# A change to a kernel

A Trainium2 kernel in Tile. Each change is traced through the code before it is run; then its result is given, and at the end why.

## The inputs

From the reference program:

~~~python
D_MODEL = 1024
BATCH = 1
SEQ = 512
DEPTH = 2
N_A_LAYERS = DEPTH // 2
N_B_LAYERS = DEPTH - N_A_LAYERS
SSM_GROUP = 16
SSM_GROUPS = D_MODEL // SSM_GROUP
SSM_STATE = 64
DT_MIN = 1e-3
DT_MAX = 1e-1
HEAD_DIM = 64
N_HEADS = D_MODEL // HEAD_DIM
DILATED_BRANCHES = ((128, 1), (512, 4), (2048, 16))
N_BRANCHES = len(DILATED_BRANCHES)
BRANCH_WIDTH = N_HEADS * HEAD_DIM
Q_WIDTH = N_BRANCHES * BRANCH_WIDTH
D_FF = 4 * D_MODEL
BLOCK = 128
EPS = 1e-6
NEG = -1e30
kernel_name = "yoco_s5_dilated_attn_hybrid"
_drawn_inputs = setup_inputs
def setup_inputs(seed: int = 0) -> dict:
    key = jax.random.key(seed)
    ks = jax.random.split(key, 24)
    f32 = jnp.float32
    def nrm(k, shape, std):
        return jax.random.normal(k, shape, f32) * std
    n_idx = jnp.arange(SSM_STATE, dtype=f32)
    gp = (N_A_LAYERS, SSM_GROUPS, SSM_STATE)
    return {
        "x": nrm(ks[0], (BATCH, SEQ, D_MODEL), 1.0),
        "c": nrm(ks[1], (BATCH, D_MODEL), 1.0),
        "ln_g": 1.0 + nrm(ks[2], (DEPTH, 2, D_MODEL), 0.02),
        "ada_w": nrm(ks[3], (DEPTH, 2, D_MODEL, 3 * D_MODEL), 0.5 * D_MODEL ** -0.5),
        "ada_b": nrm(ks[4], (DEPTH, 2, 3 * D_MODEL), 0.02),
        "ssm_lam_re": -0.5 + nrm(ks[5], gp, 0.01),
        "ssm_lam_im": math.pi * n_idx + nrm(ks[6], gp, 0.01),
        "ssm_log_dt": jax.random.uniform(ks[7], (N_A_LAYERS, SSM_GROUPS), f32, math.log(DT_MIN), math.log(DT_MAX)),
        "ssm_b_re": nrm(ks[8], gp + (SSM_GROUP,), (2 * SSM_GROUP) ** -0.5),
        "ssm_b_im": nrm(ks[9], gp + (SSM_GROUP,), (2 * SSM_GROUP) ** -0.5),
        "ssm_c_re": nrm(ks[10], (N_A_LAYERS, SSM_GROUPS, SSM_GROUP, SSM_STATE), 0.5),
        "ssm_c_im": nrm(ks[11], (N_A_LAYERS, SSM_GROUPS, SSM_GROUP, SSM_STATE), 0.5),
        "ssm_d": nrm(ks[12], (N_A_LAYERS, D_MODEL), 1.0),
        "ssm_w_glu": nrm(ks[13], (N_A_LAYERS, D_MODEL, 2 * D_MODEL), D_MODEL ** -0.5),
        "kv_g": 1.0 + nrm(ks[14], (D_MODEL,), 0.02),
        "kv_ada_w": nrm(ks[15], (D_MODEL, 2 * D_MODEL), 0.5 * D_MODEL ** -0.5),
        "kv_ada_b": nrm(ks[16], (2 * D_MODEL,), 0.02),
        "w_kv": nrm(ks[17], (D_MODEL, 2 * Q_WIDTH), D_MODEL ** -0.5),
        "attn_w_q": nrm(ks[18], (N_B_LAYERS, D_MODEL, Q_WIDTH), D_MODEL ** -0.5),
        "attn_w_o": nrm(ks[19], (N_B_LAYERS, BRANCH_WIDTH, D_MODEL), BRANCH_WIDTH ** -0.5),
        "mlp_w1": nrm(ks[20], (DEPTH, D_MODEL, D_FF), D_MODEL ** -0.5),
        "mlp_w2": nrm(ks[21], (DEPTH, D_FF, D_MODEL), D_FF ** -0.5),
        "final_g": 1.0 + nrm(ks[22], (D_MODEL,), 0.02),
    }
def setup_inputs(seed=0):
    import zlib
    import numpy as np
    out = dict(_drawn_inputs(seed))
    spreads = {}
    factors = {'ln_g': 4.254, 'ssm_lam_re': 8.0, 'kv_g': 8.0, 'kv_ada_b': 8.0, 'final_g': 2.835}
    for name, (base, spread) in spreads.items():
        noise = np.random.default_rng([zlib.crc32(name.encode()), seed]).standard_normal(out[name].shape)
        drawn = base * np.exp(spread * noise) if base else spread * noise
        out[name] = __import__('jax').numpy.asarray(drawn.astype(out[name].dtype))
    for name, factor in factors.items():
        out[name] = (out[name] * factor).astype(out[name].dtype)
    return out
~~~

## The kernel

This version passes the check below. Parts that the changes do not touch are left out, as marked.

~~~python
import math
from contextlib import ExitStack, contextmanager
import concourse.bass as bass
import concourse.tile as tile
from concourse import mybir
from concourse._compat import with_exitstack
F32 = mybir.dt.float32
F32R = mybir.dt.float32r
AF = mybir.ActivationFunctionType
ALU = mybir.AluOpType
P = 128
D = 1024
KT = D // P
T = 512
FF = 4 * D
L = 8
NC = T // L
GI = 32
EPS = 1e-6
MAGIC = 1.5 * 2.0 ** 23
TWO_PI_1 = 6.28125
TWO_PI_2 = 0.0019350051879882812
# ... lines 23 to 25 left out
TWO_PI = 6.283185
NEG = -1e30
C_ID = 0
C_ONE = 128
C_SWAP = 256
C_DK = 384
C_SG = 416
C_REP = 418
C_MSK = 546
C_BLK = 562
C_MOD = 566
C_IOTA = 598
C_N = 662
HALF = [slice(0, T // 2), slice(T // 2, T)]
M_W = [64 * (qb + 1) + (256 if qb else 128) for qb in range(4)]
def _constants():
# ... lines 42 to 64 left out
    for qb in range(4):
# ... lines 66 to 71 left out
        parts = [m2, m3, dist >= 0] + ([dist + P <= P] if qb else [])
        ms.append(np.where(np.concatenate(parts, 1), 0.0, NEG).astype(np.float32))
    return {"cst": c, "msk": np.concatenate(ms, 1)}
class Trunk:
    def __init__(self, ctx, tc, a, out):
        self.tc, self.nc, self.a, self.out = tc, tc.nc, a, out
        self.dbg = {}
        self.sb = ctx.enter_context(tc.tile_pool(name="sb", bufs=1))
        self.ps = ctx.enter_context(tc.tile_pool(name="ps", bufs=1, space=bass.MemoryType.PSUM))
        self.dram = ctx.enter_context(tc.tile_pool(name="dr", bufs=1, space=bass.MemoryType.DRAM))
        self.n = 0
    def t(self, shape, tag, bufs=1, dt=F32):
        self.n += 1
        return self.sb.tile(shape, dt, name=f"{tag}_{self.n}", tag=tag, bufs=bufs)
    def w(self, shape, dt=F32):
        return self.t(shape, "W", 13, dt)
    def hid(self, shape, dt=F32):
        return self.t(shape, "hid", 4, dt)
    def mm_ps(self):
        self.n += 1
        return self.ps.tile([P, 512], F32, name=f"mm{self.n}", tag="mm", bufs=4)
    def aux_ps(self):
        self.n += 1
        return self.ps.tile([P, 512], F32, name=f"aux{self.n}", tag="aux", bufs=4)
    def setup(self):
        nc, a = self.nc, self.a
        self.cst = self.t([P, C_N], "cst")
        nc.sync.dma_start(self.cst, a["cst"])
        self.ident = self.cst[:, C_ID:C_ID + P]
        self.ones = self.cst[:, C_ONE:C_ONE + P]
# ... lines 102 to 106 left out
        crow = self.t([KT, P], "vnat0")
        nc.sync.dma_start(crow, a["c"][0].rearrange("(k p) -> k p", p=P))
        pt = self.aux_ps()
        nc.tensor.transpose(pt[:, 0:KT], crow, self.ident[0:KT, 0:KT])
# ... lines 111 to 115 left out
        nc.vector.tensor_tensor(self.cs, pt[:, 0:KT], ex, ALU.mult)
        self.cb = self.t([P, KT, 32], "aacc")
        nc.gpsimd.tensor_copy(self.cb, self.cs.unsqueeze(2).broadcast_to([P, KT, 32]))
    def vectors_load(self):
        nc, a = self.nc, self.a
        rows = [("ln_g", a["ln_g"].rearrange("l n (k p) -> (l n k) p", p=P), 32),
                ("kv_g", a["kv_g"].rearrange("(k p) -> k p", p=P), 8),
                ("final_g", a["final_g"].rearrange("(k p) -> k p", p=P), 8),
                ("kv_b", a["kv_ada_b"].rearrange("(k p) -> k p", p=P), 16),
                ("ada_b", a["ada_b"].rearrange("l n (k p) -> (l n k) p", p=P), 96)]
        self.vec_rows = []
        for gi, grp in enumerate((rows[:4], rows[4:])):
            n = sum(r[2] for r in grp)
            nat = self.t([n, P], f"vnat{gi}")
            o = 0
            for _, ap, m in grp:
                nc.sync.dma_start(nat[o:o + m], ap)
                o += m
            self.vec_rows.append((grp, n, nat))
    def vectors(self):
        nc = self.nc
        self.vec = {}
        for gi, (grp, n, nat) in enumerate(self.vec_rows):
            pt = self.aux_ps()
            nc.tensor.transpose(pt[:, 0:n], nat, self.ident[0:n, 0:n])
            col = self.t([P, n], f"vcol{gi}")
            nc.scalar.copy(col, pt[:, 0:n])
            o = 0
            for name, _, m in grp:
                self.vec[name] = col[:, o:o + m]
                o += m
    def load_x(self):
        nc, a = self.nc, self.a
        xn = [self.hid([P, 4, 512]) for _ in range(2)]
        xv = a["x"][0].rearrange("(c i l) (s f) -> i s c l f", i=2, l=4, s=2)
        for i in range(2):
            for s in range(2):
                nc.sync.dma_start(xn[i][s * 64:(s + 1) * 64], xv[i, s])
        self.x_nat = xn
        self.h = [self.t([P, T], f"h{k}") for k in range(KT)]
    def norm_x(self):
        nc = self.nc
        xn = self.x_nat
        ss = self.t([P, L], "ss")
        junk = self.t([P, 512], "sqs")
        for l in range(L):
            nc.scalar.activation(junk, xn[l // 4][:, l % 4], AF.Square, accum_out=ss[:, l:l + 1])
        pt = self.aux_ps()
        nc.tensor.matmul(pt[:, 0:L], self.swap, ss, start=True, stop=True)
        self.rs = self.t([P, L], "rs")
        nc.scalar.activation(self.rs, pt[:, 0:L], AF.Sqrt, bias=self.eps, scale=1.0 / D)
        self.xg = [None] * 2
    def scale_x(self, hf):
        self.xg[hf] = self.w([P, 16, L, 16])
        for l in range(L):
            self.nc.scalar.activation(self.xg[hf][:, :, l], self.x_nat[l // 4][:, l % 4, hf * 256:(hf + 1) * 256]
                                      .rearrange("p (g c) -> p g c", c=16), AF.Identity, scale=self.rs[:, l:l + 1])
    def transpose_x(self, fts):
        nc = self.nc
        for ft in fts:
            for hb in range(2):
                pt = self.mm_ps().rearrange("p (r s c) -> p r s c", r=4, s=2)
                for r in range(4):
                    nc.tensor.transpose(pt[:, r], self.x_nat[hb][:, r, ft * P:(ft + 1) * P], self.ident)
                for s in range(2):
                    hv = self.h[ft + 4 * s].rearrange("p (c l) -> p l c", l=L)
                    nc.scalar.copy(hv[:, hb * 4:hb * 4 + 4], pt[:, :, s, :])
    def skip(self):
        nc = self.nc
        pt = self.aux_ps()
        nc.tensor.transpose(pt[0:32, 0:64], self.dn.rearrange("g e c -> g (e c)"), self.ident[0:64, 0:64])
        self.dT = self.t([32, 64], "dT")
        nc.scalar.copy(self.dT, pt[0:32, 0:64])
    def spread_vectors(self):
        nc = self.nc
        m = self.t([P, 3, KT], "ada0")
        nc.scalar.copy(m[:, 0:2].rearrange("p i k -> p (i k)"), self.vec["ada_b"][:, 0:16])
        nc.scalar.copy(m[:, 2], self.vec["ln_g"][:, 0:8])
        po = self.aux_ps()
        for j in range(8):
            nc.tensor.matmul(po[0:32, j * 24:(j + 1) * 24], self.cst[:, C_ID + j * 16:C_ID + (j + 2) * 16],
                             m.rearrange("p i k -> p (i k)"), start=True, stop=True)
        self.spread = self.t([32, 3, 4, 2, 8], "lam")
        for i in range(3):
            nc.scalar.copy(self.spread[:, i].rearrange("p f s j -> p j s f"),
                                  po[0:32, 0:192].rearrange("p (j i s f) -> p i j s f", i=3, j=8, s=2)[:, i])
    def ada_load(self, fts, tags):
        nc = self.nc
        w = self.a["ada_w"][0, 0].rearrange("(k p) (i s n) -> p k i s n", p=P, i=3, s=2)[:, :, 0:2, :,
                                                                                    fts[0] * P:(fts[-1] + 1) * P]
        n = len(fts) * P
        kk = 4 if n == P else 1
        tiles = []
        for j in range(KT // kk):
            if tags[j] is None:
                t = self.w([P, kk, 2, 2, n])
            else:
                t = self.t([P, kk, 2, 2, n], f"uz{tags[j]}")
            for k in range(kk):
                nc.sync.dma_start(t[:, k], w[:, j * kk + k])
                tiles.append(t[:, k])
        return tiles
    def ada_dot(self, pa, tiles, ks):
        nc = self.nc
        n = tiles[0].shape[-1]
        for k in ks:
            for j in range(4):
                nc.tensor.matmul(pa[j * 32:(j + 1) * 32, 0:n], self.cb[:, k], tiles[k][:, j // 2, j % 2],
                                 start=(k == 0), stop=(k == KT - 1), tile_position=(0, j * 32))
    def ada_first(self, fts, pa):
        nc = self.nc
        nf = len(fts)
        ng = nf * 8
        msk = self.cst[:, C_MSK:C_MSK + 16].unsqueeze(1).broadcast_to([P, ng, 16])
        sel = self.t([P, ng, 16], "vnat1" if nf == 1 else "sqs")
        nc.vector.tensor_tensor(sel, pa[:, 0:ng * 16].rearrange("p (g c) -> p g c", c=16), msk, ALU.mult)
        red = self.t([P, ng], f"red{nf}")
        nc.vector.tensor_reduce(red, sel, mybir.AxisListType.X, ALU.add)
        rep = self.cst[:, C_REP:C_REP + P]
        pm = self.aux_ps()
        sp = self.spread[:, :, fts[0]:fts[-1] + 1].rearrange("p i f s j -> p i (f s j)")
        for i in range(3):
            nc.tensor.matmul(pm[:, i * ng * 2:(i + 1) * ng * 2], rep[0:32], sp[:, i], start=(i == 0), stop=False)
        blk = self.cst[:, C_BLK:C_BLK + 4].rearrange("p (i s) -> p i s", i=2)
        rb = self.t([P, 2, nf, 2, 8], f"redb{nf}")
        for i in range(2):
            nc.vector.tensor_tensor(rb[:, i], red.rearrange("p (f g) -> p f g", f=nf).unsqueeze(2)
                                    .broadcast_to([P, nf, 2, 8]),
                                    blk[:, i].unsqueeze(1).unsqueeze(3).broadcast_to([P, nf, 2, 8]), ALU.mult)
        nc.tensor.matmul(pm[:, 0:ng * 4], rep, rb.rearrange("p i f s g -> p (i f s g)"), start=False, stop=True)
        m = self.t([P, 3, nf, 2, 8], f"mod{nf}")
        for i, ft in enumerate(fts):
            self.mod[ft] = m[:, :, i]
        def finish():
            nc.vector.tensor_copy(m.rearrange("p i f s g -> p (i f s g)"), pm[:, 0:ng * 6])
            nc.vector.scalar_tensor_tensor(m[:, 1], m[:, 1], 1.0, m[:, 2], ALU.add, ALU.mult)
        return finish
    def ssm_in_tr(self, ft):
        nc = self.nc
        self.unit[ft] = self.unit[ft] or {}
        self.unit[ft]["ups"] = []
        xg = self.xg[ft // 2]
        for hb in range(2):
            pt = self.mm_ps().rearrange("p (g x) -> p g x", g=4)
            for j in range(4):
                g = ft % 2 * 8 + hb * 4 + j
                nc.tensor.transpose(pt[:, j], xg[:, g].rearrange("p l c -> p (l c)"), self.ident)
            self.unit[ft]["ups"].append(pt)
    def ssm_in(self, ft, hbs):
        nc = self.nc
        u = self.unit[ft]
        ut = u["uu"][:, 0]
        for hb in hbs:
            pt = u["ups"][hb]
            if hb and ft > 1:
                for j in range(4):
                    for s in range(2):
                        sh, g = [self.mod[ft][:, i, s, 4 + j:5 + j] for i in range(2)]
                        cs = slice(s * NC, (s + 1) * NC)
                        nc.scalar.activation(ut[:, 4 + j, cs], pt[:, j, cs], AF.Identity, scale=g, bias=sh)
                continue
            sh, g = [self.mod[ft][:, i, :, hb * 4:hb * 4 + 4].rearrange("p s g -> p g s")
                     .unsqueeze(3).broadcast_to([P, 4, 2, NC]) for i in range(2)]
            uv = ut[:, hb * 4:hb * 4 + 4].rearrange("p g (s c) -> p g s c", s=2)
            nc.vector.tensor_tensor(uv, pt.rearrange("p g (s c) -> p g s c", s=2), g, ALU.mult)
            nc.vector.tensor_tensor(uv, uv, sh, ALU.add)
    def cmul(self, eng, outr, outi, ar, ai, br, bi, t1, t2):
        eng.tensor_tensor(outr, ar, br, ALU.mult)
        eng.tensor_tensor(t1, ai, bi, ALU.mult)
        eng.tensor_tensor(outi, ar, bi, ALU.mult)
        eng.tensor_tensor(t2, ai, br, ALU.mult)
        eng.tensor_tensor(outr, outr, t1, ALU.subtract)
        eng.tensor_tensor(outi, outi, t2, ALU.add)
    def pinned(self, *only):
        @contextmanager
        def cm():
            start = self.here()
            yield
            self.pin(start, *only)
        return cm()
    def here(self):
        return len(self.nc.cur_bb.bb.instructions)
    def pin(self, start, *only):
        nc = self.nc
        last = {}
        engines = [e.engine for e in only or (nc.tensor, nc.scalar, nc.vector, nc.gpsimd)]
        for i in nc.cur_bb.bb.instructions[start:]:
            if i.engine not in engines:
                continue
            if i.engine in last:
                self.after(i, last[i.engine])
            last[i.engine] = i
    def ssm_params(self):
        nc, a = self.nc, self.a
        v = nc.vector
        G = 64
        ld = self.t([G, 1], "ld")
        nc.sync.dma_start(ld, a["ssm_log_dt"][0].unsqueeze(1))
        lam = self.t([G, 2, G], "lam")
        nc.sync.dma_start(lam[:, 0], a["ssm_lam_re"][0])
        nc.sync.dma_start(lam[:, 1], a["ssm_lam_im"][0])
        lre, lim = lam[:, 0], lam[:, 1]
        bn = self.t([G, 2, 1024], "uz1")
        cn = self.t([G, 16, 2, G], "uz2")
        for i, nm in enumerate(("re", "im")):
            nc.sync.dma_start(bn[:, i], a["ssm_b_" + nm][0].rearrange("g n c -> g (n c)"))
        for i, nm in enumerate(("re", "im")):
            nc.sync.dma_start(cn[:, :, i], a["ssm_c_" + nm][0])
        dn = self.t([G, 2, 16], "dn")
        for e in range(2):
            nc.sync.dma_start(dn[:, e], a["ssm_d"][0].rearrange("(g c) -> g c", c=16))
        self.load_x()
        bz = self.t([P, 2, 528], "bz")
# ... lines 329 to 340 left out
        def two(y):
            return y.unsqueeze(1).broadcast_to([G, 2, G])
# ... lines 343 to 378 left out
        for vw, o, sgn in ((bn.rearrange("g i (n c) -> g c (i n)", c=16), bc[0], ((1, 1), (-1, 1))),
                           (cn.rearrange("g c i n -> g c (i n)"), bc[1], ((1, -1), (1, 1)))):
            for hb in range(2):
# ... lines 382 to 385 left out
                for j in range(2):
                    ov = o[:, j, :, hb * 8:hb * 8 + 8]
                    if j == 0 and sgn[j] == (1, 1):
                        nc.scalar.copy(ov, pv)
                        continue
                    for i in range(2):
                        od, pd = ov[i * 64:i * 64 + 64], pv[(i ^ j) * 64:(i ^ j) * 64 + 64]
# ... lines 393 to 398 left out
    def ssm_powers(self):
        nc = self.nc
        v = nc.vector
        pool = nc.gpsimd
        G = 64
        q, qx = self.q, self.qx
        pt = self.aux_ps().rearrange("p (i g) -> p i g", g=G)
        for i in range(6):
            nc.tensor.transpose(pt[:, i], q[:, i].rearrange("g s n -> g (s n)"), self.ident[0:G, 0:G])
        pw = self.w([P, 4, 8, G])
        pwr, pwi, pcr, pci = [pw[:, i] for i in range(4)]
        t1, t2, t3, t4 = [qx[:, 16 + 4 * i:20 + 4 * i] for i in range(4)]
        v.tensor_copy(pwr[:, 0], pt[:, 0])
        v.tensor_copy(pwi[:, 0], pt[:, 1])
        pc0 = pw[:, 0:2, 7]
        v.tensor_copy(pc0, pt[:, 4:6])
        rq = self.t([P, 2, GI], "rq")
        for s in range(2):
            rows = slice(s * 64, s * 64 + 64)
            v.tensor_copy(rq[rows], pt[rows, 2:4, s * GI:(s + 1) * GI])
        self.y8, self.r8 = rq[:, 0], rq[:, 1]
        self.cmul(v, pcr[:, 7], pci[:, 7], pc0[:, 0], pc0[:, 1], pwr[:, 0], pwi[:, 0], t3[:, 0], t4[:, 0])
        n = 1
        while n < 8:
            br = pwr[:, n - 1:n].broadcast_to([P, n, G])
            bi = pwi[:, n - 1:n].broadcast_to([P, n, G])
            lo, hi = slice(8 - 2 * n, 8 - n), slice(8 - n, 8)
            self.cmul(v, pcr[:, lo], pci[:, lo], pcr[:, hi], pci[:, hi], br, bi, t3[:, 0:n], t4[:, 0:n])
            m = min(n, 7 - n)
            self.cmul(pool, pwr[:, n:n + m], pwi[:, n:n + m], pwr[:, 0:m], pwi[:, 0:m], br[:, 0:m], bi[:, 0:m],
                      t1[:, 0:m], t2[:, 0:m])
            n *= 2
        self.pw = (pwr, pwi, pcr, pci, pc0[:, 0], pc0[:, 1])
    def ssm_turns(self):
        v = self.nc.vector
        er = self.hid([P, GI, NC])
        ei = self.hid([P, GI, NC])
        self.rot = (er, ei)
        c = self.cst[:, C_IOTA:C_IOTA + NC].unsqueeze(1).broadcast_to([P, GI, NC])
        v.tensor_tensor(er, c, self.y8.unsqueeze(2).broadcast_to([P, GI, NC]), ALU.mult)
        v.tensor_scalar(ei, er, MAGIC, None, ALU.add)
        v.scalar_tensor_tensor(er, ei, MAGIC, er, ALU.subtract, ALU.subtract)
    def ssm_rotation(self):
        act = self.nc.scalar.activation
        er, ei = self.rot
        act(ei, er, AF.Sin, scale=-TWO_PI)
        act(er, er, AF.Abs)
        act(er, er, AF.Sin, scale=-TWO_PI, bias=self.half_pi)
    def pw4(self, i, ft, s, n):
        g = s * GI + ft * 8
        return self.pw[i][:, 0:n, g:g + 8].rearrange("p l g -> p g l").unsqueeze(3).broadcast_to([P, 8, n, 16])
    def ch4(self, x, i, ft, s, n):
        g = s * GI + ft * 8
        return x[:, i, g:g + 8].unsqueeze(2).broadcast_to([P, 8, n, 16])
    def ssm_p_tiles(self, ft):
        u = self.unit[ft] = self.unit[ft] or {}
        u["pp"] = self.w([P, 16, 8, 16])
        u["zs"] = self.w([P, 4, 8, NC])
    def ssm_p(self, ft, s, eng, eng2=None):
        u = self.unit[ft]
        tz = u["zs"][:, 2 * s:2 * s + 2].rearrange("p i g c -> p (i g c)").rearrange("p (g l c) -> p g l c", g=8, c=16)
        for eng, g in ((eng, slice(0, 5)), (eng2, slice(5, 8))) if eng2 else ((eng, slice(0, 8)),):
            pp, tp = u["pp"][:, s * 8 + g.start:s * 8 + g.stop], tz[:, g]
            pr, pi, b1, b2 = [x[:, g] for x in (self.pw4(2, ft, s, 8), self.pw4(3, ft, s, 8),
                                               self.ch4(self.bT, 0, ft, s, 8), self.ch4(self.bT, 1, ft, s, 8))]
            eng.tensor_tensor(pp, pr, b1, ALU.mult)
            eng.tensor_tensor(tp, pi, b2, ALU.mult)
            eng.tensor_tensor(pp, pp, tp, ALU.add)
    def ssm_p_tr(self, ft, s):
        nc = self.nc
        u = self.unit[ft]
        if s == 0:
            u["pT"] = self.w([P, 16, P])
        for hb in (2 * s, 2 * s + 1):
            pt = self.aux_ps().rearrange("p (g x) -> p g x", g=4)
            for j in range(4):
                nc.tensor.transpose(pt[:, j], u["pp"][:, hb * 4 + j].rearrange("p l c -> p (l c)"), self.ident)
            nc.scalar.copy(u["pT"][:, hb * 4:hb * 4 + 4], pt)
    def ssm_q(self, ft, eng):
        nc = self.nc
        u = self.unit[ft] = self.unit[ft] or {}
        u["uu"] = (self.w if ft < 2 else self.hid)([P, 2, 8, P])
        q = u["q"] = self.t([P, 16, 8, 16], f"uz{(ft + 1) % 4}")
        fl = u["uu"][:, 1].rearrange("p g x -> p (g x)")
        for s in range(2):
            g = s * GI + ft * 8
            g8 = slice(s * 8, s * 8 + 8)
            nc.scalar.copy(q[:, g8, 0], self.cT[:, 0, g:g + 8])
            qs = q[:, g8, 1:8]
            tq = fl[:, 0:896].rearrange("p (g l c) -> p g l c", g=8, c=16)
            eng.tensor_tensor(qs, self.pw4(0, ft, s, 7), self.ch4(self.cT, 0, ft, s, 7), ALU.mult)
            eng.tensor_tensor(tq, self.pw4(1, ft, s, 7), self.ch4(self.cT, 1, ft, s, 7), ALU.mult)
            eng.tensor_tensor(qs, qs, tq, ALU.subtract)
        bz = u["bz"] = self.bz[ft % 2]
        for s in range(2):
            g = s * GI + ft * 8
            g8 = slice(s * 8, s * 8 + 8)
            b8 = bz[:, 0:512].rearrange("p (g x) -> p g x", x=32)[:, g8, 16:32]
            tb = fl[:, 896:1024].rearrange("p (g c) -> p g c", c=16)
            c0 = [self.pw[4 + i][:, g:g + 8].unsqueeze(2).broadcast_to([P, 8, 16]) for i in range(2)]
            eng.tensor_tensor(b8, c0[0], self.bT[:, 0, g:g + 8], ALU.mult)
            eng.tensor_tensor(tb, c0[1], self.bT[:, 1, g:g + 8], ALU.mult)
            eng.tensor_tensor(b8, b8, tb, ALU.add)
        dk = u["dk"] = self.t([32, 16, 32], "rstd", 2)
        for s in range(2):
            g = s * GI + ft * 8
            eng.tensor_tensor(dk[:, s * 8:s * 8 + 8], self.dT[:, g:g + 8].unsqueeze(2).broadcast_to([32, 8, 32]),
                              self.cst[0:32, C_DK:C_DK + 32].unsqueeze(1).broadcast_to([32, 8, 32]), ALU.mult)
    def ssm_k(self, ft):
        nc = self.nc
        u = self.unit[ft]
        bz, q, dk = u["bz"], u["q"], u["dk"]
        pk = self.aux_ps().rearrange("p (j x) -> p j x", j=4)
        for j in range(4):
            for i in range(3):
                for q_ in range(4):
                    g = j * 4 + q_
                    o = pk[q_ * 32:(q_ + 1) * 32, j]
                    if i == 0:
                        nc.tensor.matmul(o, bz[:, 32 * g + 16:32 * g + 48], q[:, g, 0:8].rearrange("p l c -> p (l c)"),
                                         start=True, stop=False)
                    elif i == 1:
                        nc.tensor.matmul(o[:, 16:], bz[:, 32 * g:32 * g + 32], q[:, g, 0:7].rearrange("p l c -> p (l c)"),
                                         start=False, stop=False)
                    else:
                        nc.tensor.matmul(o[:, 0:32], self.ident[0:32, 0:32], dk[:, g],
                                         start=False, stop=True, tile_position=(0, q_ * 32))
        u["pk"] = pk
    def ssm_k_copy(self, ft, rows=range(4)):
        nc = self.nc
        u = self.unit[ft]
        pk = u["pk"]
        mt = u["mt"] = self.mt[ft % 2]
        for a_ in rows:
            z0 = 2 * a_ * 16
            ar = slice(a_ * 32, (a_ + 1) * 32)
            for q_ in range(4):
                i = nc.scalar.copy(mt[ar, q_, :, z0:], pk[q_ * 32:(q_ + 1) * 32, :, 0:P - z0])
        self.act_mark = i.ins
    def ssm_rt(self, ft):
        nc = self.nc
        rt = self.unit[ft]["rt"] = self.t([P, 8, NC], "sqs")
        nc.scalar.copy(rt[:, :, 1:], self.r8[:, ft * 8:ft * 8 + 8].unsqueeze(2).broadcast_to([P, 8, NC - 1]))
        nc.gpsimd.memset(rt[:, :, 0], 0.0)
    def ssm_d(self, ft):
        nc = self.nc
        u = self.unit[ft]
        ut, pT = u["uu"][:, 0], u["pT"]
        pd = u["d"] = []
        for i in range(2):
            d = self.mm_ps().rearrange("p (g c) -> p g c", g=8)
            for gi in range(8):
                for s in range(2):
                    nc.tensor.matmul(d[s * 64:(s + 1) * 64, gi], pT[:, s * 8 + gi, i * 64:(i + 1) * 64],
                                     ut[:, gi, s * 64:(s + 1) * 64], start=True, stop=True)
            pd.append(d)
    def ssm_scan(self, ft, eng):
        nc = self.nc
        v = nc.vector
        u = self.unit[ft]
        gs = slice(ft * 8, ft * 8 + 8)
        er, ei = [x[:, gs] for x in self.rot]
        rt = u["rt"]
        dr, di = u["d"]
        zr, zi, wr, wi = [u["zs"][:, i] for i in range(4)]
        tm = self.t([P, 8, NC], "sg", 2)
        v.tensor_tensor(zr, dr, er, ALU.mult)
        v.tensor_tensor(zi, dr, ei, ALU.mult)
        v.tensor_tensor(tm, di, ei, ALU.mult)
        tn = self.t([P, 8, NC], "sg", 2)
        v.tensor_tensor(tn, di, er, ALU.mult)
        v.tensor_tensor(zr, zr, tm, ALU.add)
        v.tensor_tensor(zi, tn, zi, ALU.subtract)
        fl = "p g c -> p (g c)"
        for z, w in ((zr, wr), (zi, wi)):
            v.tensor_tensor_scan(w.rearrange(fl), rt.rearrange(fl), z.rearrange(fl), 0.0, ALU.mult, ALU.add)
        S = u["S"] = u["zs"][:, 0:2].rearrange("p i g c -> p (i g c)").rearrange("p (g s c) -> p g s c", s=2, c=NC)
        v.memset(S[:, :, :, 0], 0.0)
        n = NC - 1
        wr, wi, er, ei = [x[:, :, 0:n] for x in (wr, wi, er, ei)]
        for i, (a1, b1, op) in enumerate(((er, ei, ALU.subtract), (ei, er, ALU.add))):
            e = eng[i]
            ta, tb = [self.t([P, 8, NC], "sg" if e is v else "rstd", 2)[:, :, 0:n] for _ in range(2)]
            e.tensor_tensor(ta, wr, a1, ALU.mult)
            e.tensor_tensor(tb, wi, b1, ALU.mult)
            for s in range(2):
                rows = slice(s * 64, s * 64 + 64)
                self.mark = v.tensor_tensor(S[i * 64:i * 64 + 64, :, s, 1:], ta[rows], tb[rows], op).ins
# ... lines 587 to 605 left out
    def ssm_out_tr(self, ft):
        nc = self.nc
        y = self.unit[ft]["y"]
        eng = nc.gpsimd if ft in (1, 2) else nc.vector
        zz = self.unit[ft]["uu"][:, 1].rearrange("p g x -> p (g x)")
        z = [zz[:, s * T:(s + 1) * T] for s in range(2)]
        for hb in range(2):
            pt = self.aux_ps().rearrange("p (r s c) -> p r s c", r=4, s=2)
            for r in range(4):
                nc.tensor.transpose(pt[:, r], y[:, hb * 4 + r].rearrange("p g c -> p (g c)"), self.ident)
            for s in range(2):
                zv = z[s].rearrange("p (c l) -> p l c", l=L)
                nc.scalar.activation(zv[:, hb * 4:hb * 4 + 4], pt[:, :, s, :], AF.Gelu_apprx_tanh)
        uz = self.t([P, 4, T], f"uz{(ft + 1) % 4}", dt=F32R)
        for s in range(2):
            nc.scalar.copy(uz[:, 2 * s], z[s])
            self.z[ft + 4 * s] = (uz[:, 2 * s], uz[:, 2 * s + 1])
        def finish():
            for s in range(2):
                eng.tensor_tensor(uz[:, 2 * s + 1], z[s], uz[:, 2 * s].bitcast(F32), ALU.subtract)
        return finish
    def next_weights(self, depth=2):
        self.prefetch(depth + 1)
        return self.ready.pop(0)
    def prefetch(self, n, pool=()):
        while self.stream and len(self.ready) < n:
            p = pool[len(self.ready)] if pool else None
            self.ready.append(self.weights(self.stream.pop(0), p))
    def weight_stream(self):
# ... lines 635 to 649 left out
        return s
    def weights(self, aps, pool=None):
        nc = self.nc
        raw = self.w([P, KT, 256])
# ... lines 654 to 670 left out
    def linear(self, w, u, outs, order=range(KT)):
        for i, o in enumerate(outs):
            for _ in self.linear_steps([x[:, :, i * P:(i + 1) * P] for x in w], u, o, order):
                pass
    def linear_steps(self, w, u, o, order=range(KT), stop=True, start=True):
        nc = self.nc
        wh, wl = w
        for k in order:
            uh, ul = u[k]
            nc.tensor.matmul(o, wh[:, k], uh, start=(start and k == order[0]), stop=False)
            nc.tensor.matmul(o, wh[:, k], ul, start=False, stop=False)
            self.pe_mark = nc.tensor.matmul(o, wl[:, k], uh, start=False, stop=(stop and k == order[-1])).ins
            yield
    def side(self, n):
        ends, self.ends = self.ends, []
        for end in ends:
            end()
        for _ in range(min(n, len(self.jobs))):
            self.ends.append(self.jobs.pop(0)())
    def side_rest(self):
        while self.jobs or self.ends:
            self.side(1)
    def after(self, i, j):
        self.tc.add_manual_dep(
            i, j.name, mybir.DependencyInfo(mybir.DependencyClass.NoSync, mybir.DependencyReason.DATA), reason="order")
    def h_add(self, k, src, gate, stats, cs=slice(0, T)):
        nc = self.nc
        self.mark = nc.vector.scalar_tensor_tensor(self.h[k][:, cs], src[:, cs], gate[:, k:k + 1], self.h[k][:, cs],
                                                   ALU.mult, ALU.add).ins
        if stats:
            self.square(k, cs)
    def square(self, k, cs):
        nc = self.nc
        if k == KT - 1:
            self.sq_last = self.t([P, T // 2], "aacc")
            nc.scalar.activation(self.sq_last, self.h[k][:, cs], AF.Square)
            return
        if k == 0:
            self.sq = self.t([P, T], "sqs")
        t = self.t([P, T], "sg", 2) if k else self.sq
        nc.scalar.activation(t[:, cs], self.h[k][:, cs], AF.Square)
        if k:
            nc.vector.tensor_tensor(self.sq[:, cs], self.sq[:, cs], t[:, cs], ALU.add)
    def last_pair(self, wts, u, post):
        ps = [self.mm_ps(), self.mm_ps()]
        self.pin_start = self.here()
        for half in range(2):
            cs = HALF[half]
            uc = [(x[:, cs], y[:, cs]) for x, y in u]
            for j in range(2):
                for k, _ in enumerate(self.linear_steps(wts[j], uc, ps[j][:, cs])):
                    if half and j and k in (0, 4):
                        self.pump()
                post(j, ps, cs)
            self.pending += self.rstd(half)
    def pair(self, wt):
        return [[x[:, :, j * P:(j + 1) * P] for x in wt] for j in range(2)]
    def pump(self):
        if self.pending:
            self.pending.pop(0)()
    def pumped(self):
        while self.pending:
            self.pump()
        self.pin(self.pin_start, self.nc.tensor)
    def glu(self, gate):
        nc = self.nc
        u = [self.z[k] for k in range(KT)]
        def post(ob, ps, sg, cs=slice(0, T)):
            nc.vector.tensor_tensor(sg[:, cs], ps[:, cs], sg[:, cs], ALU.mult)
            self.h_add(ob, sg, gate, True, cs)
        def sigmoid(pg, tag="sg"):
            sg = self.t([P, T], tag, 2)
            nc.scalar.activation(sg, pg, AF.Sigmoid)
            return sg
        held = []
# ... lines 746 to 759 left out
        sg = []
# ... lines 761 to 768 left out
        pa = self.aux_ps()
# ... lines 770 to 772 left out
        def columns():
            for tb in range(2):
                for i, x in enumerate(sq):
                    nc.tensor.matmul(pa[:, 256 + tb:257 + tb], x[:, tb * P:(tb + 1) * P], self.ones[:, 0:1],
                                     start=(i == 0), stop=(i == 1))
            nc.scalar.activation(r, pa[:, 256:258], AF.Sqrt, bias=self.eps, scale=1.0 / D)
            self.dve_pump = nc.vector.reciprocal(r, r).ins
        def spread():
            for tb in range(2):
                nc.tensor.matmul(pa[:, tb * P:(tb + 1) * P], r[:, tb:tb + 1].broadcast_to([P, P]), self.ident,
                                 start=True, stop=True)
        return [columns] if self.columns_only else [columns, spread]
    def gain(self, g, scale, tag):
        o = self.t([P, KT], tag)
        self.nc.vector.scalar_tensor_tensor(o, scale, 1.0, g, ALU.add, ALU.mult)
        return o
    def u_parts(self, tiles):
        return [(tiles[k % 4][:, k // 4 * 2], tiles[k % 4][:, k // 4 * 2 + 1]) for k in range(KT)]
    def modulate(self, g, shift, u, half, share=False):
        nc = self.nc
        cs = HALF[half]
        for k in range(KT):
# ... lines 795 to 803 left out
            if share and k % 2:
                nc.scalar.activation(t, t, AF.Identity, bias=shift[:, k:k + 1])
                nc.scalar.copy(uh, t)
                nc.gpsimd.tensor_tensor(ul, t, uh.bitcast(F32), ALU.subtract)
                continue
            nc.scalar.activation(uh, t, AF.Identity, bias=shift[:, k:k + 1])
            nc.vector.scalar_tensor_tensor(ul, t, shift[:, k:k + 1], uh.bitcast(F32), ALU.add, ALU.subtract)
    def some(self, steps, n=99):
        for _ in range(n):
            next(steps, None)
    def uz_tiles(self):
        return [self.t([P, 4, T], f"uz{k}", dt=F32R) for k in range(4)]
    def hid_tiles(self):
        return [self.hid([P, 4, T], F32R) for _ in range(4)]
    def mlp(self, layer, ada, gate):
# ... lines 819 to 822 left out
        for q in range(4):
            hu = self.u_parts(self.uz_tiles())
            def act(f, ps):
                rl = self.t([P, T], "sg", 2)
                nc.scalar.activation(rl, ps, AF.Relu)
                nc.scalar.activation(hu[f][0], rl, AF.Square)
                nc.vector.tensor_tensor(rl, rl, rl, ALU.mult)
                nc.vector.tensor_tensor(hu[f][1], rl, hu[f][0].bitcast(F32), ALU.subtract)
# ... lines 831 to 859 left out
            for c in range(4):
                wt = self.next_weights(0 if q == 3 and c == 3 else 2)
                if q == 3 and c == 3:
                    self.prefetch(2)
                    self.last_pair(self.pair(wt), hu, lambda j, ps, cs: self.h_add(6 + j, ps[j], gate, True, cs))
                    continue
                ps = [self.mm_ps(), self.mm_ps()]
                self.linear(wt, hu, ps)
# ... lines 868 to 870 left out
    def masks(self):
        nc = self.nc
        self.msk = self.t([P, sum(M_W)], "bz", dt=mybir.dt.bfloat16)
        m = self.w([P, sum(M_W)])
        nc.sync.dma_start(m, self.a["msk"])
        nc.gpsimd.tensor_copy(self.msk, m)
    def attn_scores(self, pair, u, kq):
# ... lines 878 to 880 left out
        W = M_W[qb]
# ... lines 882 to 900 left out
        nc.vector.tensor_scalar(st[:, 1:2], st[:, 0:1], -0.125, None, ALU.mult)
        p = self.t([P, T], "sg", 2)
        nc.scalar.activation(p[:, 0:W], ps[:, 0:W], AF.Exp, bias=st[:, 1:2], scale=0.125, accum_out=st[:, 2:3])
        nc.vector.reciprocal(st[:, 3:4], st[:, 2:3])
# ... lines 905 to 938 left out
    def attention(self, adaq, adakv, gate):
# ... lines 940 to 945 left out
        hs = self.dram.tile([KT, P, T], F32, name="h_spill")
        for k in range(KT):
            nc.sync.dma_start(hs[k], self.h[k])
        ow = [None] * KT
        kqs, vs, oparts = [None] * KT, [None] * 4, []
        def proj_v(quad):
            vs[quad] = []
            for b in range(3):
# ... lines 954 to 958 left out
                for half in range(2):
# ... lines 960 to 966 left out
                    for j, k in order:
# ... lines 968 to 974 left out
                        for x in ukv[k]:
                            us.append(x[:, tb * P:(tb + 1) * P] if b == 0 else
                                      x.rearrange("p (j r) -> p r j", r=4)[:, tb])
                        wh, wl = wt[0][:, k], wt[1][:, k]
# ... lines 979 to 984 left out
                    if first and half:
                        for i in range(2):
                            self.some(self.modulate(gq, adaq[:, 0:8], uq, i))
                vs[quad].append(vt)
        def proj_kq(pair):
            ta = self.w([P, 4, T])
# ... lines 991 to 1007 left out
        def split_o(k):
            if not uo:
                self.uo_tiles = self.uz_tiles()
            oh, ol = [self.uo_tiles[k % 4][:, k // 4 * 2 + i] for i in range(2)]
            nc.scalar.copy(oh, ow[k])
            nc.vector.tensor_tensor(ol, ow[k], oh.bitcast(F32), ALU.subtract)
            uo.append((oh, ol))
        def out_part():
            while ow[KT - 2] is None:
                yield None
            for k in range(KT - 1):
                split_o(k)
            for c in range(2):
                wt = self.next_weights(2)
                for j in range(2 - c):
                    ps = self.mm_ps()
                    w = (wt[0][:, :, j * P:j * P + P], wt[1][:, :, j * P:j * P + P])
                    for _ in self.linear_steps(w, uo, ps, range(KT - 1), False):
                        yield 0.64
                    oparts.append((w, ps))
                if c == 1:
                    oparts.append(((wt[0][:, :, P:], wt[1][:, :, P:]), None))
        def feed():
            for pair in range(KT):
                if pair % 2 == 0:
                    yield from proj_v(pair // 2)
                yield from proj_kq(pair)
            yield from out_part()
        steps = feed()
        state = [0.0]
        def fill(t):
            state[0] += t
            while state[0] > 0:
                c = next(steps, None)
                if c is None:
                    state[0] = 0.0
                    return
                state[0] -= c
        KQ, V = 6 * 8 * 0.64, 12 * 8 * 0.327
# ... lines 1047 to 1072 left out
                        def turn_back(qb=u // 2, on=on, po=po, pair=pair):
                            nc.tensor.transpose(po[:, qb * P:(qb + 1) * P], on, self.ident)
                            if qb == 3:
                                o = ow[pair] = self.t([P, T], f"h{pair}")
                                nc.vector.tensor_copy(o.rearrange("p (b i r) -> p b r i", b=4, r=4),
                                                      po.rearrange("p (b r i) -> p b r i", b=4, r=4))
# ... lines 1079 to 1082 left out
        for k in range(KT):
            nc.sync.dma_start(self.h[k], hs[k])
        for m in range(4):
            w, ps = oparts[m]
            part = ps is not None
            if not part:
                ps = self.mm_ps()
# ... lines 1090 to 1100 left out
    def final(self):
# ... lines 1102 to 1104 left out
        for k in range(KT):
            if k % 4 == 0:
                ft = self.w([P, 4, T])
            f.append(ft[:, k % 4])
        for half in range(2):
            cs = HALF[half]
            for k in range(KT):
                nc.scalar.activation(f[k][:, cs], self.h[k][:, cs], AF.Identity, scale=g[:, k:k + 1])
            for tb in range(2):
                ts = slice((half * 2 + tb) * P, (half * 2 + tb + 1) * P)
                o = self.w([P, D])
                for hf in range(2):
# ... lines 1117 to 1125 left out
                    else:
                        nc.vector.tensor_scalar(ov, pt, r, None, ALU.mult)
                nc.sync.dma_start(self.out[0, ts], o)
    def ada_jobs(self, w, ncols, b, tag, shared=(1, 3)):
        nc = self.nc
# ... lines 1131 to 1133 left out
        def job(c0):
            raw = self.w([P, KT, 256])
            nc.sync.dma_start(raw, w[:, c0:c0 + 256].rearrange("(k p) n -> p k n", p=P))
            if c0 // 256 % 4 in shared:
                nc.gpsimd.tensor_tensor(raw, raw, self.cs.unsqueeze(2).broadcast_to([P, KT, 256]), ALU.mult)
# ... lines 1139 to 1143 left out
                i = nc.vector.tensor_scalar(acc, raw[:, 0], self.cs[:, 0:1], None, ALU.mult)
                if not self.jobs_started:
                    self.jobs_started = True
                    self.after(i.ins, self.mark)
                for k in range(1, KT):
                    nc.vector.scalar_tensor_tensor(acc, raw[:, k], self.cs[:, k:k + 1], acc, ALU.mult, ALU.add)
            def tail():
                i = nc.vector.transpose(tr, acc)
                if tr is not raw[:, 0] and self.mark is not None:
                    self.after(i.ins, self.mark)
                nc.vector.tensor_reduce(part[:, c0 // 32:c0 // 32 + 8], tr.rearrange("p (n i) -> p n i", i=32),
                                        mybir.AxisListType.X, ALU.add)
                if c0 + 256 == ncols:
                    self.ends.append(finish)
            return tail
        def finish():
            pa = self.aux_ps()
            pv = part.rearrange("p (k c) -> p c k", c=4)
            for c in range(4):
                i = nc.tensor.matmul(pa[c * 32:(c + 1) * 32, 0:nk], self.cst[:, C_MOD:C_MOD + 32], pv[:, c],
                                     start=True, stop=True, tile_position=(0, c * 32))
                if c == 0 and self.pe_mark is not None:
                    self.after(i.ins, self.pe_mark)
            nc.vector.tensor_tensor(o, pa[:, 0:nk], b, ALU.add)
        for c0 in range(0, ncols, 256):
            self.jobs.append(lambda c0=c0: job(c0))
        return o
    def ssm(self, pool, dve):
        self.mod = [None] * 4
        self.vectors_load()
        w0 = self.ada_load([0], (0, 3))
        w1 = self.ada_load([1, 2, 3], (2, 0, 3, 0, 3, 0, 3, 0))
        d0, d1 = self.aux_ps(), self.aux_ps()
        self.ssm_powers()
        self.ada_dot(d0, w0, range(KT))
        self.ssm_p_tiles(0)
        self.norm_x()
        self.vectors()
        self.skip()
        self.ssm_q(0, pool)
        self.spread_vectors()
        self.ssm_p(0, 0, dve)
        self.ssm_p_tr(0, 0)
        self.nc.vector.reciprocal(self.rs, self.rs)
        mod_end = self.ada_first([0], d0)
        self.ssm_p(0, 1, dve)
        self.scale_x(0)
        self.ssm_p_tr(0, 1)
        self.ada_dot(d1, w1, range(0, 2))
        self.ssm_in_tr(0)
        self.ada_dot(d1, w1, range(2, 4))
        self.ssm_turns()
        mod_end()
        self.ssm_rt(0)
        self.ssm_rotation()
        self.ssm_q(1, pool)
        pe = ((pool,), (pool,), (pool,))
        for n in range(4):
            self.ssm_in(n, (0,) if n > 1 else (0, 1))
            self.ssm_d(n)
            if n == 0:
                self.scale_x(1)
                self.ada_dot(d1, w1, range(4, 8))
                self.transpose_x(range(4))
            if n == 3:
                self.ssm_k_copy(2)
                self.ssm_k_copy(3, (0, 1))
            if n:
                self.ssm_out(n - 1)
            if n == 3:
                self.ssm_k_copy(3, (2, 3))
            if n < 3:
                self.ssm_p_tiles(n + 1)
                self.ssm_p(n + 1, 0, dve)
                self.ssm_p_tr(n + 1, 0)
            self.ssm_scan(n, (dve, dve if n < 3 else pool))
            if n:
                end = self.ssm_out_tr(n - 1)
            if n < 3:
                self.ssm_k(n)
                if n == 0:
                    mod_end = self.ada_first([1, 2, 3], d1)
                self.ssm_in_tr(n + 1)
                self.ssm_p(n + 1, 1, *pe[n])
                if n < 2:
                    self.ssm_q(n + 2, pool)
                if n:
                    self.ssm_in(n + 1, (1,))
                if n == 2:
                    self.ssm_k(3)
            if n == 0:
                mod_end()
            else:
                end()
            if n < 3:
                self.ssm_p_tr(n + 1, 1)
                self.ssm_rt(n + 1)
            if n < 2:
                self.ssm_k_copy(n)
        self.ssm_out(3)
        self.ssm_out_tr(3)()
    def run(self):
        nc, a = self.nc, self.a
        stop = getattr(self, "stop", None)
        self.jobs_started = False
        self.jobs, self.ends, self.mark, self.pe_mark, self.pending = [], [], None, None, []
        self.r, self.rcol, self.columns_only = [None] * 2, [None] * 2, False
        self.stream, self.ready = self.weight_stream(), []
        self.setup()
        self.z = [None] * KT
        self.unit = [None] * 4
        pool, dve = nc.gpsimd, nc.vector
        self.ssm_params()
        with self.pinned():
            self.ssm(pool, dve)
        ab = self.vec["ada_b"]
        def ada(n, gate):
            c0, c1 = (2, 3) if gate else (0, 2)
            return self.ada_jobs(a["ada_w"][n // 2, n % 2][:, c0 * D:c1 * D], (c1 - c0) * D,
                                 ab[:, n * 24 + c0 * 8:n * 24 + c1 * 8], f"ada{n}{c0}")
# ... lines 1264 to 1270 left out
        self.side_rest()
        gates.append(ada(1, True))
        adakv = self.ada_jobs(a["kv_ada_w"], 2 * D, self.vec["kv_b"], "adakv")
        ada2 = ada(2, False)
        gates.append(ada(2, True))
        ada3 = ada(3, False)
        gates.append(ada(3, True))
        self.mlp(0, ada1, gates[1])
        if stop == "h2":
# ... lines 1280 to 1291 left out
def trunk_kernel(ctx, tc, a, out):
    Trunk(ctx, tc, a, out).run()
_INS = ["x", "c", "ln_g", "ada_w", "ada_b", "ssm_lam_re", "ssm_lam_im", "ssm_log_dt", "ssm_b_re", "ssm_b_im",
        "ssm_c_re", "ssm_c_im", "ssm_d", "ssm_w_glu", "kv_g", "kv_ada_w", "kv_ada_b", "w_kv",
        "attn_w_q", "attn_w_o", "mlp_w1", "mlp_w2", "final_g"]
def kernel(**inputs):
# ... lines 1298 to 1306 left out
    for name, value in given.items():
        v = _np.ascontiguousarray(value)
        arrays[f"in_{name}_dram"] = v
        args[name] = nc.dram_tensor(f"in_{name}_dram", v.shape, _mybir.dt.from_np(v.dtype),
                                    kind="ExternalInput").ap()
    out = nc.dram_tensor("out_0_dram", (1, T, D), F32, kind="ExternalOutput").ap()
# ... lines 1313 to 1317 left out
~~~

## The check

Each version is built for the chip and then run in the instruction-level simulator with its race detector on. The run must end, and the outputs must be finite and agree with the reference within bounds. A version can fail by a data race, a semaphore race, a deadlock, NaN or inf, wrong values, a read of memory that it has not written, or a refusal by the build. The simulator fills memory that was never written with NaN and refuses most reads of bytes that still belong to an earlier tile. Tile gives a tile its slot at its first write; tiles of one tag take their slots in the order in which the code first writes them, while other ready work may be reordered; a deadlock over slots is found when the kernel is built. The race detector takes semaphore waits and drains, with what follows from them, as order. Queue order serves between TensorE's matmuls and transposes, except in the row-tile case below; on another engine it does not order a compute instruction's write after an earlier compute instruction's read, whatever the distance. It also counts as data races, when nothing orders them, two engines on one PSUM bank and 32-partition quadrant, reads included; two matmuls from different row tiles of one tiling mode into one bank and quadrant; and two Pool instructions in which different Q7 cores both read or both write the same 16 partitions, the cores being counted from each operand's start partition. A wait on an engine's compute instruction covers its earlier compute instructions. Most reads of SBUF or PSUM bytes last written under another tensor's name are refused, padding included.

## Change 1, to the kernel above

~~~diff
--- before.py
+++ after.py
@@ -152,7 +152,6 @@
             for s in range(2):
                 nc.sync.dma_start(xn[i][s * 64:(s + 1) * 64], xv[i, s])
         self.x_nat = xn
-        self.h = [self.t([P, T], f"h{k}") for k in range(KT)]
     def norm_x(self):
         nc = self.nc
         xn = self.x_nat
@@ -170,9 +169,10 @@
         for l in range(L):
             self.nc.scalar.activation(self.xg[hf][:, :, l], self.x_nat[l // 4][:, l % 4, hf * 256:(hf + 1) * 256]
                                       .rearrange("p (g c) -> p g c", c=16), AF.Identity, scale=self.rs[:, l:l + 1])
-    def transpose_x(self, fts):
-        nc = self.nc
-        for ft in fts:
+    def transpose_x(self):
+        nc = self.nc
+        self.h = [self.t([P, T], f"h{k}") for k in range(KT)]
+        for ft in range(4):
             for hb in range(2):
                 pt = self.mm_ps().rearrange("p (r s c) -> p r s c", r=4, s=2)
                 for r in range(4):
@@ -207,27 +207,30 @@
         kk = 4 if n == P else 1
         tiles = []
         for j in range(KT // kk):
-            if tags[j] is None:
-                t = self.w([P, kk, 2, 2, n])
-            else:
-                t = self.t([P, kk, 2, 2, n], f"uz{tags[j]}")
+            if tags[j] == "h":
+                t = [self.t([P, T], f"h{j % 2 * 4 + i}")[:, 0:n] for i in range(4)]
+                tiles.append(t)
+                for i in range(4):
+                    nc.sync.dma_start(t[i], w[:, j, i // 2, i % 2])
+                continue
+            t = self.t([P, kk, 2, 2, n], tags[j])
             for k in range(kk):
                 nc.sync.dma_start(t[:, k], w[:, j * kk + k])
-                tiles.append(t[:, k])
+                tiles.append([t[:, k, i // 2, i % 2] for i in range(4)])
         return tiles
     def ada_dot(self, pa, tiles, ks):
         nc = self.nc
-        n = tiles[0].shape[-1]
+        n = tiles[0][0].shape[-1]
         for k in ks:
             for j in range(4):
-                nc.tensor.matmul(pa[j * 32:(j + 1) * 32, 0:n], self.cb[:, k], tiles[k][:, j // 2, j % 2],
+                nc.tensor.matmul(pa[j * 32:(j + 1) * 32, 0:n], self.cb[:, k], tiles[k][j],
                                  start=(k == 0), stop=(k == KT - 1), tile_position=(0, j * 32))
     def ada_first(self, fts, pa):
         nc = self.nc
         nf = len(fts)
         ng = nf * 8
         msk = self.cst[:, C_MSK:C_MSK + 16].unsqueeze(1).broadcast_to([P, ng, 16])
-        sel = self.t([P, ng, 16], "vnat1" if nf == 1 else "sqs")
+        sel = self.t([P, ng, 16], "sg", 2)
         nc.vector.tensor_tensor(sel, pa[:, 0:ng * 16].rearrange("p (g c) -> p g c", c=16), msk, ALU.mult)
         red = self.t([P, ng], f"red{nf}")
         nc.vector.tensor_reduce(red, sel, mybir.AxisListType.X, ALU.add)
@@ -1171,8 +1174,8 @@
     def ssm(self, pool, dve):
         self.mod = [None] * 4
         self.vectors_load()
-        w0 = self.ada_load([0], (0, 3))
-        w1 = self.ada_load([1, 2, 3], (2, 0, 3, 0, 3, 0, 3, 0))
+        w0 = self.ada_load([0], ("uz0", "uz3"))
+        w1 = self.ada_load([1, 2, 3], ("uz2", "h", "h", "uz0", "uz3", "h", "h", "uz0"))
         d0, d1 = self.aux_ps(), self.aux_ps()
         self.ssm_powers()
         self.ada_dot(d0, w0, range(KT))
@@ -1191,20 +1194,17 @@
         self.ssm_p_tr(0, 1)
         self.ada_dot(d1, w1, range(0, 2))
         self.ssm_in_tr(0)
-        self.ada_dot(d1, w1, range(2, 4))
+        self.ada_dot(d1, w1, range(2, 5))
         self.ssm_turns()
         mod_end()
+        self.scale_x(1)
         self.ssm_rt(0)
         self.ssm_rotation()
         self.ssm_q(1, pool)
-        pe = ((pool,), (pool,), (pool,))
+        split = ((dve,), (pool,), (dve, pool))
         for n in range(4):
             self.ssm_in(n, (0,) if n > 1 else (0, 1))
             self.ssm_d(n)
-            if n == 0:
-                self.scale_x(1)
-                self.ada_dot(d1, w1, range(4, 8))
-                self.transpose_x(range(4))
             if n == 3:
                 self.ssm_k_copy(2)
                 self.ssm_k_copy(3, (0, 1))
@@ -1215,16 +1215,22 @@
             if n < 3:
                 self.ssm_p_tiles(n + 1)
                 self.ssm_p(n + 1, 0, dve)
+                if n == 0:
+                    self.ada_dot(d1, w1, range(5, 8))
+                    mod_end = self.ada_first([1, 2, 3], d1)
                 self.ssm_p_tr(n + 1, 0)
             self.ssm_scan(n, (dve, dve if n < 3 else pool))
             if n:
                 end = self.ssm_out_tr(n - 1)
             if n < 3:
+                if n == 0:
+                    self.ssm_in_tr(1)
                 self.ssm_k(n)
+                if n:
+                    self.ssm_in_tr(n + 1)
                 if n == 0:
-                    mod_end = self.ada_first([1, 2, 3], d1)
-                self.ssm_in_tr(n + 1)
-                self.ssm_p(n + 1, 1, *pe[n])
+                    self.transpose_x()
+                self.ssm_p(n + 1, 1, *split[n])
                 if n < 2:
                     self.ssm_q(n + 2, pool)
                 if n:
~~~

### Trace

1. The diff in order.
 - `load_x` no longer makes `self.h`. `transpose_x()` makes it, tags h0..h7, and runs `range(4)`.
 - `ada_load` takes full tag names. `"h"` means four `[P, T]` tiles h(j%2*4+i), sliced to n columns, with four DMAs. `tiles[k]` becomes a list of four APs.
 - `ada_dot` indexes `tiles[k][j]`.
 - `ada_first`: `sel` moves from vnat1/sqs to tag sg (2 bufs).
 - `ssm`: new w1 tags; dots split 0-2, 2-5, 5-8; `scale_x(1)` goes before `ssm_q(1)`; `ada_first([1,2,3])` goes before `ssm_p_tr(1,0)` and the scan; `ssm_in_tr(1)` goes before `ssm_k(0)`; `transpose_x` goes after `ssm_k(0)`; `split` spreads `ssm_p(n+1, 1)` over DVE, Pool, then both.

2. Do the shapes of `ada_load` still agree? w0 has n=128, kk=4: j=0,1 give tiles `[P,4,2,2,128]` (2048 floats, 8 KiB, uz size), and each k appends four `[P,128]` APs. w1 has n=384, kk=1, so j equals k. The h branch runs for j=1,2,5,6 and `w[:, j, i // 2, i % 2]` is `[P,384]`, matching `[:, 0:n]`. Index j in the dot was `j // 2, j % 2`, and the list has that order. `tiles[0][0].shape[-1]` is n. Every w1 branch appends exactly one entry per j, so `tiles[k]` is right for all eight.

3. Who owns the h slots? First writes: j=1 fills h4..h7, j=2 h0..h3, j=5 h4..h7, j=6 h0..h3, then `transpose_x` h0..h7. Generation two of h4..h7 waits for dot k=1, in `range(0, 2)`; that of h0..h3 for k=2, in `range(2, 5)`. Generation three waits for k=5 and 6, in `range(5, 8)`, which stands before `transpose_x` on TensorE. Generation three's waits point backwards; generation two's DMAs are written ahead of the dots they wait for, but those dots need only loads written before these DMAs. The matmuls read only columns 0:384, which the DMA wrote. The final h is written in all 512 columns: hb=0 gives l 0..3, hb=1 l 4..7, and ft, s cover k 0..7. No stale bytes remain.

4. And uz? uz0: w0[0], w1[3], w1[7], then q of ft=3. uz3: w0[1], w1[4], then q of ft=2. uz2: w1[0], then q of ft=1. w1[3] and w1[4] wait for d0's dots, done before. w1[7] waits for k=3, in the 2-5 dots. `ssm_q(1)` needs k=0 done; `ssm_q(2)`, late in n=0, needs k=4; `ssm_q(3)`, in n=1, needs k=7, done in n=0. The sync DMAs are written in the order j=0..7, and j=5's wait on k=1 needs nothing written behind it: the printed x, vector and w0 loads all precede. No cycle.

5. Can PSUM tag mm (4 slots) jam? First-write order: ups0 (2), d of unit 0 (2), ups1 (2), then eight of `transpose_x`. ups0 is freed by `ssm_in(0)` on DVE, and ups1 takes those slots. ups1 stays until `ssm_in(1)` and, for the second half, also in n=1. The eight transposes therefore use two slots, those of d. These come free when `ssm_scan(0)` has read dr and di; DVE reaches it after `ssm_in(0)`, `ssm_p(1,0)`, and the `ada_first` work, none of which waits for `transpose_x`. The third tile waits for the first's two `scalar.copy` instructions, whose only inputs are that tile's transposes and the h slots of step 3. It proceeds through the eighth.

6. Tag aux (4): d1 opens at the 0-2 dots and closes when `sel` has read it. In n=0 the tiles are d1, pm, two of `ssm_p_tr(1,0)`, pk, two of `ssm_p_tr(1,1)`. Can pm be a trap, since `finish` is called late? pm is held from `ada_first` to `mod_end()`, with pk held to `ssm_k_copy(0)`. That leaves two slots for the last two p_tr tiles, and these are freed by ScalarE copies. During `ssm_p_tr(1,0)` d1 is already read before the last pm matmul, so pm plus two are live. It fits, and each pm gets its own bank.

7. pm order on TensorE: the `start=(i == 0)` matmul, two more, then `rep` with `rb`, which waits for DVE's `sel`, `red`, `rb`. Those need the last dot of d1, issued earlier. DVE's preceding `ssm_p(1, 0)` needs pw, bT and W slots. No mutual wait.

8. `sel` in sg: 24*16=384 floats against 512. Sequence: sel of ft 0, sel of three, then tm and tn of scan 0. Two slots; each sel dies at its `tensor_reduce`. Moving it off sqs matters: rt(0) holds sqs until the scan, which now comes after `ada_first`. With sg there is no such wait. The scan's ta, tb take slots after tm and tn are read, as DVE order gives them.

9. `self.mod[ft]` for 1..3 is bound at `ada_first` and filled by `finish`. First reader is `ssm_in(1, (0, 1))` in n=1; `mod_end()` ran at the end of n=0 and the name was rebound after the first `mod_end()` call. Correct values.

10. `scale_x(1)` reads `self.rs` after `reciprocal` and x_nat, which lives. W first-write order now has xg1 before uu1, eight printed tiles by then (pw, uu0, pp0, zs0, pT0, xg0, xg1, uu1) of 13; pp0 is released by `ssm_p_tr(0,1)`. W tiles of left-out `ssm_params` lines cannot be counted. Should xg1 wait, the releasing work (`ssm_p_tr`, `ssm_d(0)`) needs no ScalarE instruction after `scale_x(1)`: `ssm_in(0)` and `mod_end` are DVE. Closed on the printed lines.

11. hid: xn0, xn1, er, ei fill 4. uu of unit 2 needs xn0 free; its last readers are the transposes of `transpose_x`, which stand before `ssm_q(2)`. uu of unit 3 takes xn1 likewise in n=1. Safe.

12. The two-engine `ssm_p(3, 1, dve, pool)`: the tuple is evaluated before `eng` is rebound. DVE gets pp 8..12 and tz 0..4; Pool gets pp 13..15 and tz 5..7. tz is zs[:,2:4], 1024 floats as 8×8×16, so the halves are disjoint bytes; both read pw and bT, which is no conflict. Pool operands all start at partition 0 over 128, so core k keeps its partitions, and no PSUM is named, which the Trainium skill's GPSIMD page forbids. `ssm_p_tr(3,1)` reads pp 8..15 and depends on both; scan 3's writes to zs follow tracked reads. Slicing the broadcast views on dim 1 is legal.

13. Order of h users after: `glu` and the rest see h complete. Pinned engines have no backward edge, since pins follow program order. `ssm_out`'s left-out lines may use mm, sg or W; its place in the loop is unmoved.

14. Weighing: no fault was found. The riskiest new access is the DMA of w1[5], w1[6] into h slots followed by `scalar.copy` into the same slots; it is closed by `self.ada_dot(d1, w1, range(5, 8))` standing ahead of `transpose_x`. Next is the two-slot squeeze in mm, closed by the scan on DVE. The residue is unseen tag users. The forecast is a pass.

Verdict before the run: it passes the check (chance of passing: 85 in 100).

### Result

The version passed the check.

## Why change 1 passed

A near version deadlocked:

~~~text
DeadlockException: Deadlock detected!
Tile sqs_97_590 (needed by I-591, InstTensorTensor from kernel.py::234) is waiting for a slot of tag 'sqs' of pool 'sb' (bufs=1); all of that tag's slots are held by sqs_89_510.
Tile hid_130_765 (needed by I-769, InstTensorTensor from kernel.py::493) is waiting for a slot of tag 'hid' of pool 'sb' (bufs=4); all of that tag's slots are held by hid_14_95, hid_15_96, hid_86_494, hid_87_495.
If the tiles on a line above must be live at the same time, raise bufs= for their tag or give some of them another tag.
  line 1319, in kernel: with _tile.TileContext(nc, schedule_with_timeline_sim=True) as tc:
~~~

From that version to this one:

~~~diff
--- before.py
+++ after.py
@@ -231,5 +231,5 @@
         ng = nf * 8
         msk = self.cst[:, C_MSK:C_MSK + 16].unsqueeze(1).broadcast_to([P, ng, 16])
-        sel = self.t([P, ng, 16], "vnat1" if nf == 1 else "sqs")
+        sel = self.t([P, ng, 16], "sg", 2)
         nc.vector.tensor_tensor(sel, pa[:, 0:ng * 16].rearrange("p (g c) -> p g c", c=16), msk, ALU.mult)
         red = self.t([P, ng], f"red{nf}")
~~~

The easiest place to break was the scratch tile `sel` of `ada_first([1, 2, 3], d1)`. The change moves that call ahead of `ssm_scan(0, ...)`, while `ssm_rt(0)` has already written `rt` into the only slot of tag `sqs`. That slot comes free only after `tensor_tensor_scan` in the scan reads `rt`. In the near version `sel` still asked for `sqs`, and inside `with self.pinned():` VectorE keeps program order, so the scan stands behind the instruction that waits for the scan's release. The message says this: `sqs_97_590`, needed by I-591, waits on `sqs_89_510`, likely `rt`.

The `hid` line is likely a consequence. `rep` with `rb` waits for `sel`, TensorE is pinned, and `transpose_x` behind it never reads `x_nat`, so the first write of unit 2's `uu` gets no slot.

`sel = self.t([P, ng, 16], "sg", 2)` breaks the cycle: its two slots are read out by `tensor_reduce`, earlier on the same engine than `tm` and `tn`. In the kernel before the change `sqs` was safe because `ada_first([1, 2, 3], d1)` stood after the scan. The deciding rule, a slot at first write in code order, comes from the check's statement and the message. The deadlock was found at build, so no program reaches a chip.

The trace in hindsight. Step 8 decided it: "rt(0) holds sqs until the scan, which now comes after `ada_first`" is exactly the cycle the near version met, and 384 floats against 512 recounts correctly. Step 14 ranked the h slots and mm as riskiest and left this place out. Step 11's four holders of `hid` match the message's four. Steps 10 and 13 rested on left-out users of W, mm and sg; the pass settles that the slots suffice in this build. It also settles, for the simulator only, the two-engine `ssm_p(3, 1, dve, pool)` of step 12. Step 4 omits that `cn` holds `uz2` before w1[0], which does not change its finding.

To carry over. When a change moves a call ahead of the reader of a one-slot tile on a pinned engine, list each scratch tile in the moved call by tag and check that the slot's present holder is last read earlier in that engine's order.
